# A change to a kernel

A Trainium2 kernel in Tile for eight cores. Each change is traced through the code before it is run; then its result is given, and at the end why.

## The inputs

From the reference program:

~~~python
D_MODEL = 1024
BATCH = 1
SEQ = 512
DEPTH = 1
GRID_W = 64
CTX_LEN = 256
N_HEADS = 8
QK_NOPE_DIM = 64
QK_ROPE_DIM = 32
V_HEAD_DIM = 64
Q_LORA_RANK = 384
KV_LORA_RANK = 256
ROPE_THETA = 10000.0
CONV_DIM = 512
CONV_WIDTH = 3
D_FF = 2816
Q_BLOCK = 128
EPS = 1e-6
ATTN_DIM = N_HEADS * V_HEAD_DIM
KV_END = KV_LORA_RANK
KR_END = KV_END + QK_ROPE_DIM
Q_END = KR_END + Q_LORA_RANK
CX_END = Q_END + CONV_DIM
CB_END = CX_END + CONV_DIM
CC_END = CB_END + CONV_DIM
GA_END = CC_END + D_MODEL
GC_END = GA_END + D_MODEL
IN_COLS = GC_END
kernel_name = 'hybrid_mla_shortconv_convffn_dit_block'
_drawn_inputs = setup_float32
def setup_float32(seed: int = 0) -> dict:
    key = jax.random.key(0)
    ks = jax.random.split(key, 24)
    L, D = DEPTH, D_MODEL
    def nrm(k, shape, fan_in, gain=1.0):
        return jax.random.normal(k, shape, jnp.float32) * (gain * fan_in ** -0.5)
    def norm_gain(k, shape):
        return 1.0 + 0.05 * jax.random.normal(k, shape, jnp.float32)
    def bias(k, shape):
        return 0.02 * jax.random.normal(k, shape, jnp.float32)
    return {
        'x': jax.random.normal(ks[0], (BATCH, SEQ, D), jnp.float32),
        'c': jax.random.normal(ks[1], (BATCH, D), jnp.float32),
        'ctx': jax.random.normal(ks[2], (BATCH, CTX_LEN, D), jnp.float32),
        'c_ctx': jax.random.normal(ks[3], (D,), jnp.float32),
        'w_ada': nrm(ks[4], (L, D, 6 * D), D, 0.5),
        'b_ada': bias(ks[5], (L, 6 * D)),
        'norm1_g': norm_gain(ks[6], (L, D)),
        'w_in': nrm(ks[7], (L, D, IN_COLS), D),
        'q_norm_g': norm_gain(ks[8], (L, Q_LORA_RANK)),
        'kv_norm_g': norm_gain(ks[9], (L, KV_LORA_RANK)),
        'w_uq': nrm(ks[10], (L, Q_LORA_RANK, N_HEADS * (QK_NOPE_DIM + QK_ROPE_DIM)), Q_LORA_RANK),
        'w_ukv': nrm(ks[11], (L, KV_LORA_RANK, N_HEADS * (QK_NOPE_DIM + V_HEAD_DIM)), KV_LORA_RANK),
        'conv_w': nrm(ks[12], (L, CONV_WIDTH, CONV_DIM), CONV_WIDTH),
        'conv_b': bias(ks[13], (L, CONV_DIM)),
        'w_attn_out': nrm(ks[14], (L, ATTN_DIM, D), ATTN_DIM),
        'w_conv_out': nrm(ks[15], (L, CONV_DIM, D), CONV_DIM),
        'w_o': nrm(ks[16], (L, D, D), D),
        'norm2_g': norm_gain(ks[17], (L, D)),
        'w_up': nrm(ks[18], (L, D, 2 * D_FF), D),
        'ffn_conv_w': nrm(ks[19], (L, CONV_WIDTH, 2 * D_FF), CONV_WIDTH),
        'ffn_conv_b': bias(ks[20], (L, 2 * D_FF)),
        'w_down': nrm(ks[21], (L, D_FF, D), D_FF),
        'final_g': norm_gain(ks[22], (D,)),
    }
def setup_float32(seed=0):
    import zlib
    import numpy as np
    out = dict(_drawn_inputs(seed))
    spreads = {}
    factors = {'ctx': 8.0,
     'c_ctx': 4.159,
     'norm1_g': 3.045,
     'q_norm_g': 8.0,
     'kv_norm_g': 8.0,
     'w_uq': 4.16,
     'conv_b': 26.147,
     'norm2_g': 3.579,
     'ffn_conv_b': 8.0}
    for name, (base, spread) in spreads.items():
        noise = np.random.default_rng([zlib.crc32(name.encode()), seed]).standard_normal(out[name].shape)
        drawn = base * np.exp(spread * noise) if base else spread * noise
        out[name] = __import__('jax').numpy.asarray(drawn.astype(out[name].dtype))
    for name, factor in factors.items():
        out[name] = (out[name] * factor).astype(out[name].dtype)
    return out
def setup_inputs():
    return {k: jnp.asarray(v).astype(jnp.bfloat16) for k, v in setup_float32(0).items()}
~~~

## The kernel

This version passes the check below.

~~~python
import contextlib
import numpy as np
import ml_dtypes
from concourse import bass, mybir
from concourse.libnrt import PhysicalAddress, get_dma_mask_from_physical
from concourse.replica_groups import logical_to_physical_core_id
AF = mybir.ActivationFunctionType
ALU = mybir.AluOpType
AX = mybir.AxisListType
BF = mybir.dt.bfloat16
F32 = mybir.dt.float32
R8 = ("core_a", "core_b", "hbm")
GROUPS = [list(range(8))]
EPS = 1e-6
def input_shard_spec():
    return {
        "w_ada": (None, R8, None),
        "c": (None, R8),
        "c_ctx": (R8,),
        "ctx": (None, R8, None),
        "conv_w": (None, None, R8),
        "conv_b": (None, R8),
        "w_down": (None, R8, None),
    }
def rope_tables():
    t = np.arange(512)
    inv = 10000.0 ** (-np.arange(0, 16, 2, dtype=np.float64) / 16)
    ang = np.stack([(t // 64)[:, None] * inv, (t % 64)[:, None] * inv], axis=1)
    cos = np.repeat(np.cos(ang)[:, :, None, :], 2, axis=2).reshape(512, 32)
    sin = np.sin(ang)
    sgn = np.stack([-sin, sin], axis=2).reshape(512, 32)
    tab = np.zeros((8, 128, 160))
    for r in range(8):
        own = slice(64 * r, 64 * r + 64)
        tab[r, 0:64, 0:64] = 1.0
        tab[r, 64:96, 0:64] = cos[own].T
        tab[r, 96:128, 0:64] = sgn[own].T
        tab[r, :, 0:64] *= 96 ** -0.5
        tab[r, 0:32, 64:128] = cos[own].T
        tab[r, 32:64, 64:128] = sgn[own].T
        tab[r, 0:32, 128:160] = 1.0
    dup = np.zeros((64, 128))
    for i in range(64):
        dup[i, 64 + i % 32] = 1.0
        dup[i, 96 + i % 32] = 1.0
    return tab.reshape(1024, 160), dup
def kernel(tc, ins, outs):
    nc = tc.nc
    out = outs[0]
    pid = nc.partition_id()
    tab_np, dup_np = rope_tables()
    tab_d = nc.inline_tensor(tab_np.astype(np.float32), name="ropetab")
    dup_d = nc.inline_tensor(dup_np.astype(np.float32), name="krdup")
    id_d = nc.inline_tensor(np.eye(128).astype(ml_dtypes.bfloat16), name="ident")
    V, S, T, G = nc.vector, nc.scalar, nc.tensor, nc.gpsimd
    def after(a, b):
        tc.add_manual_dep(a.ins, b.ins.name,
                          mybir.DependencyInfo(mybir.DependencyClass.Sync, mybir.DependencyReason.DATA),
                          reason="order of issue")
    state = {"next": 0}
    def exchange(*parts):
        cc, first = state["cc"], state["next"]
        state["next"] += len(parts)
        incs = [cc.remote_dma_broadcast_einops(d, s, remote_sem=cc.sems[first + i], **{form: pat})
                for i, (d, s, form, pat) in enumerate(parts)]
        def arrive(which=range(len(parts))):
            for i in which:
                cc.wait_inc(cc.sems[first + i], incs[i], acquire=[parts[i][0]])
        return arrive
    with tc.manual_schedule(engines={mybir.EngineType.SP, mybir.EngineType.PE, mybir.EngineType.DVE, mybir.EngineType.Activation, mybir.EngineType.Pool}), tc.sbuf_pool(name="sb", bufs=1) as sb, \
            contextlib.ExitStack() as stack, contextlib.ExitStack() as links:
        pools = [stack.enter_context(tc.tile_pool(name="ps", bufs=1, space=bass.MemoryType.PSUM)), 4]
        def big(name, rows=128):
            return pools[0].tile([rows, 1024], F32, name=name, tag="big", bufs=2)
        def bank(name, dt=F32):
            return pools[0].tile([128, 512 if dt == F32 else 1024], dt, name=name, tag="bank", bufs=pools[1])
        def st(shape, name, dt=BF, **kw):
            return sb.tile(shape, dt, name=name, **kw)
        xr = st([96, 1024], "xr")
        ada = st([128, 6144], "ada", tag="ada")
        ccol = st([128, 2], "ccol")
        ident = st([128, 128], "ident_sb")
        prm = st([80, 128], "prm")
        wmk = st([128, 8, 320], "wmk")
        wmq = st([128, 8, 384], "wmq")
        loc = st([128, 160], "loc", F32)
        dup = st([64, 128], "dup", F32)
        wuq = st([128, 3, 768], "wuq")
        wukv = st([128, 2, 1024], "wukv")
        wc = st([128, 8, 3, 64], "wc")
        wg = st([128, 8, 2, 128], "wg")
        cw = st([8, 352], "cw")
        cw2 = st([4, 64], "cw2")
        wao = st([128, 4, 1024], "wao", tag="wao")
        wco = st([128, 4, 1024], "wco")
        wo = st([128, 8, 1024], "wo")
        wup = st([128, 8, 704], "wup", tag="fall1")
        wdn = st([128, 3, 1024], "wdn")
        w_in = ins["w_in"][0].rearrange("(k p) f -> p k f", p=128)
        w_up = ins["w_up"][0].rearrange("(k p) f -> p k f", p=128)
        x = ins["x"][0]
        sy = nc.sync.dma_start
        G.dma_start(out=xr[64:96], in_=ins["ctx"][0])
        G.dma_start(out=prm[0:48], in_=ins["b_ada"].rearrange("o (t f) -> (o t) f", f=128))
        G.dma_start(out=prm[48:56], in_=ins["norm1_g"].rearrange("o (t f) -> (o t) f", f=128))
        sy(out=ccol[:, 0:1], in_=ins["c"][:].rearrange("o p -> p o"))
        sy(out=ccol[:, 1:2], in_=ins["c_ctx"][:].unsqueeze(1))
        sy(out=ada[:, 0:1024], in_=ins["w_ada"][0][:, 0:1024])
        sy(out=ada[:, 1024:2048], in_=ins["w_ada"][0][:, 1024:2048])
        sy(out=ident[:], in_=id_d[:])
        sy(out=xr[0:64], in_=x[bass.ds(pid * 64, 64), :])
        sy(out=wmk[:, 0:4, 0:288], in_=w_in[:, 0:4, 0:288])
        sy(out=wmk[:, 4:8, 0:288], in_=w_in[:, 4:8, 0:288])
        w_ukv = ins["w_ukv"][0].rearrange("(k p) f -> p k f", p=128)
        dmy = st([1, 8], "dmy", F32)
        allp_a = st([128, 8, 32], "allp_a", F32)
        allp_b = st([128, 8, 8], "allp_b", F32)
        allp_d = st([128, 8, 16], "allp_d", F32)
        allp_c = st([128, 8, 8], "allp_c", F32)
        hall = st([128, 8, 8, 64], "hall", tag="fall0")
        KT = st([128, 8, 96], "KT")
        qT = st([128, 8, 64], "qT")
        vv = st([96, 8, 64], "vv")
        zall = st([128, 8, 64], "zall")
        gall = [st([128, 8, 64], f"gall{j}") for j in range(2)]
        oall = st([128, 8, 64], "oall")
        hfa = [st([128, 8, 2, 64], f"hfa{j}") for j in range(4)]
        rv = [st([128, 8, n, 64], f"rcv{q}") for q, n in enumerate((2, 2, 2, 1, 1))]
        state["cc"] = links.enter_context(tc.collective(
            replica_groups=GROUPS, sems=6, shared_outs=[t[:] for t in (allp_a, hall, KT, qT, vv)]))
        for p0, g in ((72, ins["q_norm_g"]), (75, ins["kv_norm_g"]), (56, ins["norm2_g"])):
            v = g.rearrange("o (t f) -> (o t) f", f=128)
            G.dma_start(out=prm[p0:p0 + v.shape[0]], in_=v)
        G.dma_start(out=prm[64:72], in_=ins["final_g"].rearrange("(t f) -> t f", f=128))
        G.dma_start(out=cw2[0:3], in_=ins["conv_w"][0])
        G.dma_start(out=cw2[3:4], in_=ins["conv_b"][:])
        def table(i, func):
            S.activation(dmy[:, i:i + 1], epst[0:1], func)
        ones = st([128, 128], "ones")
        epst = st([128, 1], "epst", F32)
        zer = st([128, 512], "zer")
        pr = st([64, 514], "pr")
        V.memset(zer[:], 0.0)
        V.memset(ones[:], 1.0)
        V.memset(epst[:], EPS)
        V.memset(pr[:, 0:1], 0.0)
        V.memset(pr[:, 513:514], 0.0)
        wcount = [0]
        def warm(n):
            wcount[0] += 1
            b = bank(f"warm{wcount[0]}")
            for i in range(n):
                T.matmul(b[:], zer[:, 0:128], zer[:], start=True, stop=True)
        warm(9)
        ch = st([128, 2], "ch", F32)
        ce = st([128, 2], "ce", F32)
        scf = st([128, 2], "scf", F32)
        schl = st([128, 2, 2], "schl")
        V.tensor_scalar(ch[:], ccol[:], -1.0, 80.0, ALU.mult, ALU.min)
        S.activation(ce[:], ch[:], AF.Exp)
        table(0, AF.Sqrt)
        V.tensor_scalar(ce[:], ce[:], 1.0, None, ALU.add)
        V.reciprocal(ce[:], ce[:])
        V.tensor_tensor(scf[:], ce[:], ccol[:], ALU.mult)
        V.tensor_copy(schl[:, 0], scf[:])
        V.tensor_tensor(schl[:, 1], scf[:], schl[:, 0], ALU.subtract)
        def mod_part(name, t0, n, nv, allp):
            mp = bank("mp_" + name)
            for t in range(n):
                for j in range(nv):
                    last = T.matmul(mp[:, nv * t:nv * t + nv], ada[:, (t0 + t) * 128:(t0 + t + 1) * 128], schl[:, j, 0:nv], start=(j == 0), stop=(j == nv - 1))
            return mp, n, nv, allp, name, last
        def mod_send(mp, n, nv, allp, name, last):
            part = st([128, nv * n], "part_" + name, F32)
            red = st([128, n, nv], "red_" + name, F32)
            trig = V.tensor_copy(part[:], mp[:, 0:nv * n])
            send = lambda: exchange((allp[:], part[:], "repeat", "R p f -> S p R f"))
            return send, lambda: V.tensor_reduce(red[:].rearrange("p t v -> p (t v)"), allp[:].rearrange("p r f -> p f r"), AX.X, ALU.add), red, trig
        mp_a = mod_part("a", 0, 16, 2, allp_a)
        last_a = mp_a[-1]
        send_a, reduce_a, red, _ = mod_send(*mp_a)
        arrive_a = send_a()
        after(sy(out=wmq[:], in_=w_in[:, :, 288:672]), last_a)
        sy(out=wukv[:], in_=w_ukv)
        sy(out=wuq[:], in_=ins["w_uq"][0].rearrange("(k p) f -> p k f", p=128))
        sy(out=loc[:], in_=tab_d[bass.ds(pid * 128, 128), :])
        sy(out=dup[:], in_=dup_d[:])
        fw = ins["ffn_conv_w"][0]
        fb = ins["ffn_conv_b"]
        for j in range(2):
            G.dma_start(out=cw[4 * j:4 * j + 3], in_=fw[:, bass.ds(pid * 352 + 2816 * j, 352)])
            G.dma_start(out=cw[4 * j + 3:4 * j + 4], in_=fb[:, bass.ds(pid * 352 + 2816 * j, 352)])
        junk = st([96, 1024], "junk")
        rsx = st([96, 1], "rsx", F32)
        dgh = st([96, 2, 96], "dgh")
        S.activation(junk[:], xr[:], AF.Square, scale=1.0 / 32, accum_out=rsx[:])
        S.activation(rsx[:], rsx[:], AF.Sqrt, bias=epst[0:96])
        V.reciprocal(rsx[:], rsx[:])
        V.tensor_scalar(dgh[:, 0], ident[0:96, 0:96], rsx[:], None, ALU.mult)
        V.scalar_tensor_tensor(dgh[:, 1], ident[0:96, 0:96], rsx[:], dgh[:, 0], ALU.mult, ALU.subtract)
        warm(2)
        xo = bank("xo", BF)
        xoT = st([128, 8, 64], "xoT")
        for k in range(8):
            T.transpose(xo[:, k * 64:(k + 1) * 64], xr[0:64, k * 128:(k + 1) * 128], ident[0:64, 0:64])
        pc = st([128, 80], "pc", F32)
        pt = bank("pt_prm", BF)
        T.transpose(pt[:, 0:56], prm[0:56, :], ident[0:56, 0:56])
        V.tensor_copy(pc[:, 0:56], pt[:, 0:56])
        warm(4)
        ptx = [big("ptx0"), big("ptx1")]
        for k in range(8):
            c0 = 96 * (k % 4)
            for j in range(2):
                T.matmul(ptx[k // 4][:, c0:c0 + 96], xr[:, k * 128:(k + 1) * 128], dgh[:, j], start=(j == 0), stop=(j == 1))
        warm(6)
        px = [ptx[j][:, 0:384].rearrange("p (k t) -> p k t", t=96) for j in range(2)]
        for h in range(2):
            S.copy(wmk[:, :, 288:320].rearrange("p k (a h j) -> p k a h j", a=2, h=2)[:, :, :, h],
                   wmk[:, :, 256:288].rearrange("p k (a h j) -> p k a h j", a=2, h=2)[:, :, :, 1 - h])
        arrive_a()
        reduce_a()
        modu = st([128, 2, 8, 2], "modu", F32)
        V.tensor_tensor(modu[:].rearrange("p c t v -> p (c t) v"), red[:],
                        pc[:, 0:16].unsqueeze(2).broadcast_to([128, 16, 2]), ALU.add)
        a1 = st([128, 8, 2], "a1", F32)
        V.scalar_tensor_tensor(a1[:], modu[:, 1], 1.0, pc[:, 48:56].unsqueeze(2).broadcast_to([128, 8, 2]), ALU.add, ALU.mult)
        hl = st([128, 8, 96], "hl")
        xnT = st([128, 8, 64], "xnT", F32)
        xcT = st([128, 8, 32], "xcT", F32)
        hct = st([128, 8, 32], "hct", F32)
        sls = [slice(0, 4), slice(4, 8)]
        for j in range(2):
            V.tensor_tensor(xnT[:, sls[j]], px[j][:, :, 0:64], a1[:, sls[j], 0:1].broadcast_to([128, 4, 64]), ALU.mult)
            S.copy(xcT[:, sls[1 - j]], px[1 - j][:, :, 64:96])
            G.tensor_tensor(hct[:, sls[1 - j]], xcT[:, sls[1 - j]], a1[:, sls[1 - j], 1:2].broadcast_to([128, 4, 32]), ALU.mult)
        for j in range(2):
            mh = V.tensor_tensor(hl[:, sls[j], 0:64], xnT[:, sls[j]], modu[:, 0, sls[j], 0:1].broadcast_to([128, 4, 64]), ALU.add)
            G.tensor_tensor(hl[:, sls[1 - j], 64:96], hct[:, sls[1 - j]], modu[:, 0, sls[1 - j], 1:2].broadcast_to([128, 4, 32]), ALU.add)
        hall_in = exchange((hall[:], hl[:, :, 0:64], "repeat", "R p k t -> S p R k t"))
        V.tensor_copy(xoT[:].rearrange("p k t -> p (k t)"), xo[:, 0:512])
        for j in (2, 0):
            l = sy(out=wc[:, :, j, :], in_=w_in[:, :, bass.ds(pid * 64 + 672 + 512 * j, 64)])
            if j == 2:
                after(l, mh)
        lk = [bank("lk0"), bank("lk1")]
        lq = bank("lq")
        regions = [(lk[0], wmk, 0, 128, 0, 96), (lk[1], wmk, 128, 128, 0, 96), (lq, wmk, 256, 64, 192, 96),
                   (lq, wmq, 0, 128, 0, 64), (lq, wmq, 128, 128, 64, 64), (lq, wmq, 256, 128, 128, 64)]
        for kk in (range(4, 8), range(4)):
            for lp, w, c0, m, o0, n in regions[:2]:
                for k in kk:
                    T.matmul(lp[0:m, o0:o0 + n], w[:, k, c0:c0 + m], hl[:, k, 0:n], start=(k == 4), stop=(k == 3))
        pt2 = bank("pt_prm2", BF)
        T.transpose(pt2[:, 0:77], prm[0:77, :], ident[0:77, 0:77])
        V.tensor_copy(pc[:, 56:77], pt2[:, 56:77])
        for lp, w, c0, m, o0, n in regions[2:]:
            for k in range(8):
                T.matmul(lp[0:m, o0:o0 + n], w[:, k, c0:c0 + m], hl[:, k, 0:n], start=(k == 0), stop=(k == 7))
        sqk = st([128, 192], "sqk")
        sqq = st([128, 192], "sqq")
        krt = st([64, 96], "krt", F32)
        chi = st([128, 384], "chi")
        clo = st([128, 384], "clo")
        groups = [(lk[0], 0, 96, 75, 0), (lk[1], 0, 96, 76, 96), (lq, 0, 64, 72, 192), (lq, 64, 64, 73, 256), (lq, 128, 64, 74, 320)]
        def lows(which):
            for lp, i0, n, g, o0 in which:
                V.scalar_tensor_tensor(clo[:, o0:o0 + n], lp[:, i0:i0 + n], pc[:, g:g + 1], chi[:, o0:o0 + n], ALU.mult, ALU.subtract)
        wuq2 = st([128, 3, 8, 128], "wuq2")
        wq4 = wuq[:].rearrange("p k (n d) -> p k n d", d=96)
        def widen(k, copy, copy2):
            copy(wuq2[:, k, :, 0:96], wq4[:, k])
            for h in range(2):
                copy2(wuq2[:, k, :, 96:128].rearrange("p n (a h j) -> p n a h j", a=2, h=2)[:, :, :, h],
                      wq4[:, k, :, 64:96].rearrange("p n (a h j) -> p n a h j", a=2, h=2)[:, :, :, 1 - h])
        for lp, i0, n, g, o0 in groups[:2]:
            V.tensor_scalar(chi[:, o0:o0 + n], lp[:, i0:i0 + n], pc[:, g:g + 1], None, ALU.mult)
        lows(groups[:2])
        for k in range(2):
            S.activation(sqk[:, 96 * k:96 * k + 96], lk[k][:, 0:96], AF.Square, scale=1.0 / 16)
        for lp, i0, n, g, o0 in groups[2:]:
            S.activation(chi[:, o0:o0 + n], lp[:, i0:i0 + n], AF.Copy, scale=pc[:, g:g + 1])
        S.activation(sqq[:], lq[:, 0:192], AF.Square, scale=384 ** -0.5)
        widen(0, V.tensor_copy, V.tensor_copy)
        widen(1, V.tensor_copy, S.copy)
        lows(groups[2:])
        V.tensor_tensor(krt[:], lq[0:64, 192:288], loc[0:64, 64:160], ALU.mult)
        sp = bank("sp")
        for k in range(2):
            T.matmul(sp[:, 0:96], ones[:], sqk[:, 96 * k:96 * k + 96], start=(k == 0), stop=(k == 1))
        for k in range(2):
            T.matmul(sp[0:96, 96:97], sqk[:, 96 * k:96 * k + 96], ones[:, 0:1], start=(k == 0), stop=(k == 1))
        rsb = st([128, 160], "rsb", F32)
        rst = st([96, 1], "rst", F32)
        krs = st([128, 96], "krs")
        S.activation(rsb[:, 0:96], sp[:, 0:96], AF.Sqrt, bias=epst[:])
        S.activation(rst[:], sp[0:96, 96:97], AF.Sqrt, bias=epst[0:96])
        widen(2, G.tensor_copy, G.tensor_copy)
        tq = st([128, 64], "tq", F32)
        kp = big("kp")
        for h in range(8):
            c0 = 512 * (h // 4) + 96 * (h % 4)
            i = 0
            for cs in (chi, clo):
                for k in range(2):
                    T.matmul(kp[0:64, c0:c0 + 96], wukv[:, k, h * 128:h * 128 + 64], cs[:, 96 * k:96 * k + 96], start=(i == 0), stop=(i == 3))
                    i += 1
        sp2 = bank("sp2")
        for k in range(3):
            T.matmul(sp2[:, 0:64], ones[:], sqq[:, 64 * k:64 * k + 64], start=(k == 0), stop=(k == 2))
        S.activation(rsb[:, 96:160], sp2[:, 0:64], AF.Sqrt, bias=epst[:])
        table(1, AF.Tanh)
        qp = bank("qp")
        for h in range(8):
            i = 0
            for cs in (chi, clo):
                for k in range(3):
                    T.matmul(qp[:, h * 64:h * 64 + 64], wuq2[:, k, h, :], cs[:, 192 + 64 * k:256 + 64 * k], start=(i == 0), stop=(i == 5))
                    i += 1
        krp = bank("krp")
        T.matmul(krp[:, 0:96], dup[:], krt[:], start=True, stop=True)
        S.copy(krs[64:128, :], krp[64:128, 0:96])
        vp = bank("vp")
        for k in range(2):
            T.matmul(vp[0:96, :].rearrange("p (h d) -> p h d", d=64), chi[:, 96 * k:96 * k + 96],
                     wukv[:, k, :].rearrange("p (h d) -> p h d", d=128)[:, :, 64:128], start=(k == 0), stop=(k == 1))
        kl = st([64, 8, 96], "kl")
        V.reciprocal(rst[:], rst[:])
        V.reciprocal(rsb[:, 0:96], rsb[:, 0:96])
        V.reciprocal(rsb[:, 96:160], rsb[:, 96:160])
        G.tensor_tensor(tq[:], loc[:, 0:64], rsb[:, 96:160], ALU.mult)
        for j in range(2):
            gk = V.tensor_tensor(kl[:, 4 * j:4 * j + 4, :], kp[0:64, 512 * j:512 * j + 384].rearrange("p (h t) -> p h t", t=96),
                            rsb[0:64, 0:96].unsqueeze(1).broadcast_to([64, 4, 96]), ALU.mult)
        vl = st([96, 8, 64], "vl")
        gv = S.activation(vl[:].rearrange("p h d -> p (h d)"), vp[0:96, :], AF.Copy, scale=rst[:])
        ql = st([128, 8, 64], "ql")
        mq = V.tensor_tensor(ql[:], qp[:].rearrange("p (h t) -> p h t", t=64), tq[:].unsqueeze(1).broadcast_to([128, 8, 64]), ALU.mult)
        kv_in = exchange((KT[0:64], kl[:], "rearrange", "R p S t -> S p R t"),
                         (KT[64:128], krs[64:128, :], "repeat", "R p t -> S p R t"),
                         (qT[:], ql[:], "rearrange", "R p S t -> S p R t"),
                         (vv[:], vl[:], "rearrange", "R p S t -> S p R t"))
        hall_in()
        kv_in()
        links.close()
        state["next"] = 0
        state["cc"] = links.enter_context(tc.collective(
            replica_groups=GROUPS, sems=5, shared_outs=[t[:] for t in (allp_b, zall, *gall, oall)]))
        V2 = st([128, 6, 64], "V2")
        for a in range(4):
            G.tensor_copy(V2[32 * a:32 * a + 32, 4:6, :], vv[64:96].rearrange("p (r a) d -> p r a d", a=4)[:, :, a])
        chain = [sy(out=wc[:, :, 1, :], in_=w_in[:, :, bass.ds(pid * 64 + 1184, 64)]),
                 sy(out=wg[:], in_=w_in[:, :, bass.ds(pid * 256 + 2208, 256)].rearrange("p k (c f) -> p k c f", c=2))]
        wao_d = ins["w_attn_out"][0].rearrange("(k p) f -> p k f", p=128)
        wco_d = ins["w_conv_out"][0].rearrange("(k p) f -> p k f", p=128)
        wo_d = ins["w_o"][0].rearrange("(k p) f -> p k f", p=128)
        def loads(w, d, n):
            for j in range(0, w.shape[1], n):
                chain.append(sy(out=w[:, j:j + n], in_=d[:, j:j + n]))
        loads(wco, wco_d, 1)
        def ada_load(c0, c1):
            return sy(out=ada[:, c0:c1], in_=ins["w_ada"][0][:, c0:c1])
        chain.append(ada_load(2048, 3072))
        loads(wao, wao_d, 1)
        for k in (0, 2, 4, 6):
            chain.append(sy(out=wo[:, k:k + 1], in_=wo_d[:, k:k + 1]))
        after(chain[0], gv)
        for i in range(4, len(chain)):
            after(chain[i], chain[i - (4 if i < len(chain) - 4 else 3)])
        h2 = hall[:].rearrange("p r k t -> p k r t")
        sbg = st([64, 512], "sbg")
        sx = st([64, 512], "sx")
        gt = st([128, 2, 512], "gt")
        zT = st([64, 8, 64], "zT")
        widths = (128, 128, 96, 128, 128, 96)
        cols = (0, 128, 256, 352, 480, 608)
        pw = bank("pw", BF)
        T.transpose(pw[0:64, 32:36], cw2[:], ident[0:4, 0:4])
        for j in range(3):
            T.transpose(pw[0:widths[j], j * 8:j * 8 + 8], cw[:, cols[j]:cols[j] + widths[j]], ident[0:8, 0:8])
        w2c = st([64, 4], "w2c", F32)
        V.tensor_copy(w2c[:], pw[0:64, 32:36])
        fc = st([128, 3, 8], "fc", F32)
        for k in range(3):
            V.tensor_copy(fc[0:widths[k], k, :], pw[0:widths[k], k * 8:k * 8 + 8])
        cp = bank("cp")
        def cproj(k0, k1):
            for k in range(k0, k1):
                T.matmul(cp[0:64, :].rearrange("p (r t) -> p r t", t=64), wc[:, k, 2, :], h2[:, k], start=(k == 0), stop=(k == 7))
        cproj(0, 4)
        Q2 = qT[:].rearrange("p r t -> p (r t)")
        nmx = st([128, 4], "nmx", F32)
        sm = st([128, 4], "sm", F32)
        rsm = st([128, 4], "rsm", F32)
        oT = st([64, 8, 64], "oT")
        Ps, ss, PTs = {}, {}, {}
        def scores(t):
            s = big(f"s{t}")
            for n0, k0, n in ((0, 0, 64), (512, 64, 32)):
                T.matmul(s[:, n0:n0 + 8 * n].rearrange("p (r t) -> p r t", t=n), Q2[:, t * 128:(t + 1) * 128],
                         KT[:, :, k0:k0 + n], start=True, stop=True)
            ss[t] = s
        def soft(t):
            s = ss[t]
            V.reduce_max(nmx[:, t:t + 1], s[:, 0:768], AX.X, negate=True)
            Ps[t] = st([128, 768], "P", tag="P", bufs=3)
            S.activation(Ps[t][:], s[:, 0:768], AF.Exp, bias=nmx[:, t:t + 1], accum_out=sm[:, t:t + 1])
        def xproj(half):
            if half == 0:
                gps["x"] = bank("xp")
            for k in range(4 * half, 4 * half + 4):
                T.matmul(gps["x"][:].rearrange("p (r t) -> p r t", t=64), wc[:, k, 0:2, :].rearrange("p j f -> p (j f)"), h2[:, k], start=(k == 0), stop=(k == 7))
        cz = st([64, 512], "cz", F32)
        def zmul():
            V.tensor_tensor(pr[:, 1:513], gps["x"][0:64, :], sx[:], ALU.mult)
            S.copy(sbg[:], gps["x"][64:128, :])
        def zstep(i):
            if i == 0:
                S.activation(cz[:], pr[:, 0:512], AF.Identity, scale=w2c[:, 0:1], bias=w2c[:, 3:4])
            elif i < 3:
                V.scalar_tensor_tensor(cz[:], pr[:, i:i + 512], w2c[:, i:i + 1], cz[:], ALU.mult, ALU.add)
            else:
                G.tensor_tensor(zT[:].rearrange("p s t -> p (s t)"), cz[:], sbg[:], ALU.mult)
                return exchange((zall[0:64], zT[:], "rearrange", "R p S t -> S p R t"))
        gps = {}
        def gate(j, half):
            if half == 0:
                gps[j] = bank(f"gp{j}")
            for k in range(4 * half, 4 * half + 4):
                T.matmul(gps[j][:].rearrange("p (r t) -> p r t", t=64), wg[:, k, j, :], h2[:, k], start=(k == 0), stop=(k == 7))
            if half:
                return S.activation(gt[:, j, :], gps[j][:], AF.Tanh, scale=0.5)
        def diag(t):
            V.reciprocal(rsm[:, t:t + 1], sm[:, t:t + 1])
            dgs[t] = st([128, 128], "dg", tag="dg", bufs=2)
            V.tensor_scalar(dgs[t][:], ident[:], rsm[:, t:t + 1], None, ALU.mult)
        def flip(t):
            PTs[t] = st([128, 6, 128], "PT", tag="PT", bufs=2)
            for j in range(2):
                pjs[t, j] = bank(f"p{j}_{t}")
                for k in range(4 - 2 * j):
                    T.matmul(pjs[t, j][:, k * 128:(k + 1) * 128], Ps[t][:, (4 * j + k) * 128:(4 * j + k + 1) * 128], dgs[t][:], start=True, stop=True)
        def take(t):
            V.tensor_copy(PTs[t][:, 0:4].rearrange("p k q -> p (k q)"), pjs[t, 0][:])
            S.copy(PTs[t][:, 4:6].rearrange("p k q -> p (k q)"), pjs[t, 1][:, 0:256])
        def values(t):
            ops[t] = bank(f"op{t}")
            for k in range(6):
                T.matmul(ops[t][0:64, 0:128], V2[:, k, :], PTs[t][:, k, :], start=(k == 0), stop=(k == 5))
        def put(t):
            return V.tensor_copy(oT[:, 2 * t:2 * t + 2].rearrange("p s t -> p (s t)"), ops[t][0:64, 0:128])
        dgs, pjs, ops = {}, {}, {}
        scores(0)
        scores(1)
        cproj(4, 8)
        soft(0)
        S.copy(sx[:], cp[0:64, :])
        soft(1)
        xproj(0)
        diag(0)
        flip(0)
        scores(2)
        take(0)
        for two in range(2):
            S.copy(V2[64 * two:64 * two + 64, 0:4, :], vv[0:64].rearrange("p (r two) d -> p r two d", two=2)[:, :, two])
        diag(1)
        xproj(1)
        soft(2)
        flip(1)
        take(1)
        values(0)
        put(0)
        scores(3)
        zmul()
        diag(2)
        zstep(0)
        soft(3)
        gate(0, 0)
        flip(2)
        take(2)
        values(1)
        put(1)
        gate(0, 1)
        g0_in = exchange((gall[0][:], gt[:, 0, :], "rearrange", "R p (S t) -> S p R t"))
        diag(3)
        zstep(1)
        gate(1, 0)
        zstep(2)
        z_in = zstep(3)
        flip(3)
        take(3)
        values(2)
        put(2)
        values(3)
        lo = put(3)
        o_in = exchange((oall[0:64], oT[:], "rearrange", "R p S t -> S p R t"))
        gg = gate(1, 1)
        mp_b = mod_part("b", 16, 8, 1, allp_b)
        g1_in = exchange((gall[1][:], gt[:, 1, :], "rearrange", "R p (S t) -> S p R t"))
        dtap = st([96, 3, 128], "dtap")
        chain = [sy(out=wo[:, k:k + 1], in_=wo_d[:, k:k + 1]) for k in (1, 3, 5, 7)]
        after(chain[0], lo)
        after(chain[2], gg)
        for j in range(3, 5):
            chain.append(ada_load(1024 * j, 1024 * j + 1024))
        def wup_load(j):
            return sy(out=wup[:, :, 352 * j:352 * j + 352], in_=w_up[:, :, bass.ds(pid * 352 + 2816 * j, 352)])
        wup_load(1)
        def paired(a):
            return a[:].rearrange("p (r two) t -> p r two t", two=2)
        z_in()
        V.tensor_copy(paired(zall)[64:128, :, 0], paired(zall)[0:64, :, 1])
        send_b, reduce_b, red2, _ = mod_send(*mp_b)
        arrive_b = send_b()
        g0_in()
        o_in()
        g1_in()
        arrive_b()
        links.close()
        state["next"] = 0
        state["cc"] = links.enter_context(tc.collective(
            replica_groups=GROUPS, sems=6, shared_outs=[t[:] for t in (allp_d, allp_c, *hfa)]))
        for k in range(3):
            G.tensor_scalar(dtap[:, k, :], ident[0:96, :], fc[0:96, 2, k:k + 1], None, ALU.mult)
        modl = st([128, 32], "modl", F32)
        g1h = st([128, 8], "g1h", F32)
        a2 = st([128, 8], "a2", F32)
        yc = bank("yc")
        for m in range(8):
            for k in range(4):
                T.matmul(yc[:, m * 64:m * 64 + 64], wco[:, k, m * 128:(m + 1) * 128], zall[:, 2 * k, :], start=(k == 0), stop=(k == 3))
        t2 = st([128, 8, 64], "t2")
        def par(a, j):
            return a.rearrange("p (r c) t -> p r c t", c=2)[:, :, j]
        S.copy(paired(oall)[64:128, :, 0], paired(oall)[0:64, :, 1])
        table(2, AF.Sqrt)
        ya = [bank("ya0"), bank("ya1")]
        t1 = st([128, 8, 64], "t1")
        for j in range(2):
            for m in range(j, 8, 2):
                for k in range(4):
                    T.matmul(ya[j][:, (m // 2) * 64:(m // 2) * 64 + 64], wao[:, k, m * 128:(m + 1) * 128], oall[:, 2 * k, :], start=(k == 0), stop=(k == 3))
        def t2_mul(j):
            V.scalar_tensor_tensor(par(t2[:], j), gall[j][:, 4:8], 1.0, par(yc[:].rearrange("p (m t) -> p m t", t=64), j), ALU.add, ALU.mult)
        def t1_mul(j):
            V.scalar_tensor_tensor(par(t1[:], j), gall[j][:, 0:4], 1.0,
                                   ya[j][:, 0:256].rearrange("p (m t) -> p m t", t=64), ALU.add, ALU.mult)
        def t1_add(j):
            V.tensor_tensor(par(t1[:], j), par(t1[:], j), par(t2[:], j), ALU.add)
        t2_mul(0)
        t1_mul(0)
        t2_mul(1)
        t1_add(0)
        t1_mul(1)
        t1_add(1)
        warm(2)
        reduce_b()
        V.tensor_tensor(modl[:, 0:8], red2[:, :, 0], pc[:, 16:24], ALU.add)
        V.tensor_scalar(g1h[:], modl[:, 0:8], 0.5, None, ALU.mult)
        x1T = st([128, 8, 64], "x1T", F32)
        sq1 = st([128, 8, 64], "sq1")
        xa = st([128, 8, 64], "xa", F32)
        groups = ((0, 4), (4, 7), (7, 8))
        wps = [bank(f"wp{j}") for j in range(3)]
        def wo_part(m0, m1, wp, k):
            for m in range(m0, m1):
                T.matmul(wp[:, (m - m0) * 64:(m - m0) * 64 + 64], wo[:, k, m * 128:(m + 1) * 128], t1[:, k, :], start=(k == 0 and m == m0), stop=(k == 7 and m == m1 - 1))
        for k in (0, 2, 4, 6, 1, 3):
            for (m0, m1), wp in zip(groups, wps):
                wo_part(m0, m1, wp, k)
        for (m0, m1), wp in zip(groups, wps):
            for k in (5, 7):
                wo_part(m0, m1, wp, k)
        def x1_scale(m0, m1, wp):
            sl, n = slice(m0, m1), m1 - m0
            V.tensor_tensor(x1T[:, sl], wp[:, 0:64 * n].rearrange("p (m t) -> p m t", t=64), g1h[:, sl].unsqueeze(2).broadcast_to([128, n, 64]), ALU.mult)
        def x1_add(m0, m1, wp):
            sl, n = slice(m0, m1), m1 - m0
            V.tensor_tensor(x1T[:, sl], x1T[:, sl], xoT[:, sl], ALU.add)
            S.activation(sq1[:, sl], x1T[:, sl], AF.Square, scale=1.0 / 32)
        gw = [(m0, m1, wp) for (m0, m1), wp in zip(groups, wps)]
        x1_scale(*gw[0])
        x1_scale(*gw[1])
        x1_add(*gw[0])
        x1_scale(*gw[2])
        x1_add(*gw[1])
        x1_add(*gw[2])
        send_d, reduce_d, red4, pd = mod_send(*mod_part("d", 24, 16, 1, allp_d))
        arrive_d = send_d()
        after(wup_load(0), pd)
        arrive_d()
        warm(2)
        ssp = bank("ssp")
        for k in range(8):
            T.matmul(ssp[:, 0:64], ones[:], sq1[:, k, :], start=(k == 0), stop=(k == 7))
        warm(12)
        rs2 = st([128, 64], "rs2", F32)
        S.activation(rs2[:], ssp[:, 0:64], AF.Sqrt, bias=epst[:])
        table(4, AF.Silu)
        reduce_d()
        V.reciprocal(rs2[:], rs2[:])
        hf = st([128, 8, 64], "hf")
        V.tensor_tensor(modl[:, 8:24], red4[:, :, 0], pc[:, 24:40], ALU.add)
        def h2_norm(j):
            sl = slice(2 * j, 2 * j + 2)
            V.tensor_tensor(xa[:, sl], x1T[:, sl], rs2[:].unsqueeze(1).broadcast_to([128, 2, 64]), ALU.mult)
        h2_norm(0)
        V.scalar_tensor_tensor(a2[:], modl[:, 16:24], 1.0, pc[:, 56:64], ALU.add, ALU.mult)
        for j in range(4):
            if j < 3:
                h2_norm(j + 1)
            k = 2 * j
            S.activation(hf[:, k + 1], xa[:, k + 1], AF.Identity, scale=a2[:, k + 1:k + 2], bias=modl[:, 9 + k:10 + k])
            lh = V.tensor_scalar(hf[:, k], xa[:, k], a2[:, k:k + 1], modl[:, 8 + k:9 + k], ALU.mult, ALU.add)
        hf_in = exchange(*[(hfa[j][:], hf[:, 2 * j:2 * j + 2], "repeat", "R p k t -> S p R k t") for j in range(4)])
        hf_in()
        after(ada_load(5120, 6144), lh)
        after(sy(out=wdn[:, 0:2, :], in_=ins["w_down"][0][0:256].rearrange("(k p) f -> p k f", p=128)), lh)
        sy(out=wdn[0:96, 2, :], in_=ins["w_down"][0][256:352])
        stack.close()
        pools[:] = [stack.enter_context(tc.tile_pool(name="ps2", bufs=1, space=bass.MemoryType.PSUM)), 8]
        act = st([128, 3, 512], "act")
        ups = {}
        def up_part(i, j, q):
            w, c0 = widths[i], cols[i + 3 * j]
            if q == 0:
                ups[i, j] = bank(f"up{i}_{j}")
            for k in range(2):
                T.matmul(ups[i, j][0:w, :].rearrange("p (r t) -> p r t", t=64), wup[:, 2 * q + k, c0:c0 + w],
                         hfa[q][:, :, k, :], start=(q == 0 and k == 0), stop=(q == 3 and k == 1))
        upad = st([96, 514], "upad")
        V.memset(upad[:, 0:1], 0.0)
        V.memset(upad[:, 513:514], 0.0)
        fall = [st([64, 8, 256], f"fall{j}", tag=tag) for j, tag in enumerate(("fall0", "wuq", "wao", "wco"))]
        for f in fall:
            G.memset(f[:].bitcast(F32), 0.0)
        x1h = st([128, 128], "x1h")
        x1l = st([128, 128], "x1l")
        x1e = x1T[:, 6:8, :].rearrange("p c t -> p (c t)")
        G.tensor_copy(x1h[:], x1e)
        G.tensor_tensor(x1l[:], x1e, x1h[:], ALU.subtract)
        dgf = st([128, 8, 128], "dgf")
        G.tensor_tensor(dgf[:], ident[:].unsqueeze(1).broadcast_to([128, 8, 128]), pc[:, 64:72].unsqueeze(2).broadcast_to([128, 8, 128]), ALU.mult)
        cvs = {}
        cv = {}
        def tap(i, j):
            w, f0 = widths[i], 4 * j
            cv[i, j] = st([128, 512], "cv", F32, tag=f"cv{j}", bufs=2)
            cvs[i, j] = st([128, 512], "cvb", tag=f"cvb{j}", bufs=2)
            S.activation(cv[i, j][0:w, :], ups[i, j][0:w, :], AF.Identity, scale=fc[0:w, i, f0 + 1:f0 + 2], bias=fc[0:w, i, f0 + 3:f0 + 4])
        def left(i, j):
            w, f0 = widths[i], 4 * j
            c = cv[i, j]
            V.scalar_tensor_tensor(c[0:w, 1:512], ups[i, j][0:w, 0:511], fc[0:w, i, f0:f0 + 1], c[0:w, 1:512], ALU.mult, ALU.add)
            G.tensor_copy(cvs[i, j][0:w, 511:512], c[0:w, 511:512])
        def right(i, j):
            w, f0 = widths[i], 4 * j
            V.scalar_tensor_tensor(cvs[i, j][0:w, 0:511], ups[i, j][0:w, 1:512], fc[0:w, i, f0 + 2:f0 + 3], cv[i, j][0:w, 0:511], ALU.mult, ALU.add)
        gsx = {}
        def silu(i):
            w = widths[i]
            gsx[i] = st([128, 512], "gs", tag="gs", bufs=2)
            if i < 2:
                S.activation(gsx[i][0:w, :], cvs[i, 0][0:w, :], AF.Silu)
            else:
                gc = bank("gc")
                for k in range(3):
                    T.matmul(gc[0:w, :], dtap[0:w, k, 0:w], upad[0:w, k:k + 512], start=(k == 0), stop=(k == 2))
                S.activation(gsx[i][0:w, :], gc[0:w, :], AF.Silu, bias=fc[0:w, i, 3:4])
        def gated(i):
            w = widths[i]
            V.tensor_tensor(act[0:w, i, :], cvs[i, 1][0:w, :], gsx[i][0:w, :], ALU.mult)
        dps = {}
        part = st([128, 8, 512], "dpart", tag="ada")
        def down(c, ks):
            if c not in dps:
                dps[c] = bank(f"dp{c}")
            for k in ks:
                w = widths[k]
                T.matmul(dps[c][:], wdn[0:w, k, c * 128:(c + 1) * 128], act[0:w, k, :], start=(k == 0), stop=(k == 2))
        for q in range(3):
            up_part(0, 1, q)
            up_part(0, 0, q)
        up_part(0, 1, 3)
        tap(0, 1)
        up_part(0, 0, 3)
        mp_c = mod_part("c", 40, 8, 1, allp_c)
        tap(0, 0)
        left(0, 1)
        left(0, 0)
        send_c, reduce_c, red3, _ = mod_send(*mp_c)
        arrive_c = send_c()
        arrive_c()
        right(0, 1)
        right(0, 0)
        silu(0)
        for q in range(4):
            up_part(1, 1, q)
        tap(1, 1)
        left(1, 1)
        gated(0)
        for q in range(4):
            up_part(1, 0, q)
        tap(1, 0)
        right(1, 1)
        left(1, 0)
        for q in range(4):
            up_part(2, 1, q)
        tap(2, 1)
        right(1, 0)
        silu(1)
        reduce_c()
        V.tensor_tensor(modl[:, 24:32], red3[:, :, 0], pc[:, 40:48], ALU.add)
        left(2, 1)
        gated(1)
        right(2, 1)
        links.close()
        state["next"] = 0
        state["cc"] = links.enter_context(tc.collective(
            replica_groups=GROUPS, sems=5, shared_outs=[t[:] for t in rv]))
        for q in range(4):
            up_part(2, 0, q)
        S.copy(upad[:, 1:513], ups[2, 0][0:96, :])
        for c in range(4):
            down(c, (0,))
        silu(2)
        table(5, AF.Sqrt)
        gated(2)
        pieces = ((0, 2), (2, 4), (4, 6), (6, 7), (7, 8))
        def evac(c):
            if c % 2:
                S.activation(part[:, c, :], dps[c][:], AF.Copy, scale=modl[:, 24 + c:25 + c])
            else:
                V.tensor_scalar(part[:, c, :], dps[c][:], modl[:, 24 + c:25 + c], None, ALU.mult)
        for c in range(4, 7):
            down(c, (0,))
        down(0, (1,))
        down(1, (1,))
        for c in range(7):
            down(c, (2,) if c < 2 else (1, 2))
            evac(c)
        hd = [bank("dp7a"), bank("dp7b")]
        for j in range(2):
            for k in range(3):
                w = widths[k]
                T.matmul(hd[j][:, 0:256], wdn[0:w, k, 896:1024], act[0:w, k, 256 * j:256 * j + 256], start=(k == 0), stop=(k == 2))
        V.tensor_scalar(part[:, 7, 0:256], hd[0][:, 0:256], modl[:, 31:32], None, ALU.mult)
        S.activation(part[:, 7, 256:512], hd[1][:, 0:256], AF.Copy, scale=modl[:, 31:32])
        rv_in = exchange(*[(rv[q][:], part[:, a:b], "rearrange", "R p c (S t) -> S p R c t") for q, (a, b) in enumerate(pieces)])
        rv_in()
        x2b = st([128, 8, 64], "x2b")
        sq2 = st([128, 8, 64], "sq2")
        nsp = bank("nsp")
        ot = [bank(f"ot{c}") for c in range(4)]
        where = ((0, 0), (1, 0), (0, 1), (1, 1), (2, 0), (3, 0), (2, 1), (3, 1))
        def turn(c):
            b, o = where[c]
            T.matmul(ot[b][0:64, o * 128:(o + 1) * 128], x2b[:, c, :], dgf[:, c, :], start=(o == 0), stop=(o == 1))
        def sums(c):
            T.matmul(nsp[0:64, 0:1], sq2[:, c, :], ones[:, 0:1], start=(c == 0), stop=(c == 7))
        fps = [bank(f"fp{hh}") for hh in range(3)]
        groups = (((0, 1), 0, 4), ((2,), 4, 2), ((3, 4), 6, 2))
        for hh, (qs, c0, n) in enumerate(groups):
            fp = fps[hh]
            if hh == 1:
                T.matmul(fps[2][:, 0:128], ident[:], x1h[:], start=True, stop=False)
                T.matmul(fps[2][:, 0:128], ident[:], x1l[:], start=False, stop=False)
            for q in qs:
                a, b = pieces[q]
                if q == 1:
                    red3 = st([128, 64], "red3", F32)
                    V.tensor_reduce(red3[:], rv[1][:, :, 1, :].rearrange("p r t -> p t r"), AX.X, ALU.add)
                    b -= 1
                for r in range(8):
                    T.matmul(fp[:, 64 * (a - c0):64 * (b - c0)], ident[:], rv[q][:, r, 0:b - a].rearrange("p c t -> p (c t)"),
                             start=(r == 0 and hh < 2), stop=(r == 7 and (hh < 2 or q == qs[-1])))
            sl = slice(c0, c0 + n)
            xs = x2b[:, sl, :]
            if hh == 2:
                S.activation(sq2[:, sl, :].rearrange("p c t -> p (c t)"), fp[:, 0:64 * n], AF.Square, scale=1.0 / 32)
                V.tensor_copy(xs.rearrange("p c t -> p (c t)"), fp[:, 0:64 * n])
            else:
                m = 3 if hh == 0 else n
                V.tensor_tensor(x2b[:, c0:c0 + m, :].rearrange("p c t -> p (c t)"), fp[:, 0:64 * m], x1T[:, c0:c0 + m, :].rearrange("p c t -> p (c t)"), ALU.add)
                if hh == 0:
                    V.tensor_tensor(x2b[:, 3, :], red3[:], x1T[:, 3, :], ALU.add)
                S.activation(sq2[:, sl, :], xs, AF.Square, scale=1.0 / 32)
        for c in range(6):
            sums(c)
        turn(0)
        sums(6)
        sums(7)
        for c in range(1, 8):
            turn(c)
        rs3 = st([64, 1], "rs3", F32)
        S.activation(rs3[:], nsp[0:64, 0:1], AF.Sqrt, bias=epst[0:64])
        V.reciprocal(rs3[:], rs3[:])
        fin = [st([64, 256], f"fin{j}") for j in range(4)]
        for j in range(4):
            b, o = 2 * (j // 2), 128 * (j % 2)
            V.tensor_scalar(fin[j][:, 0:128], ot[b][0:64, o:o + 128], rs3[:], None, ALU.mult)
            S.activation(fin[j][:, 128:256], ot[b + 1][0:64, o:o + 128], AF.Copy, scale=rs3[:])
        links.close()
        with tc.collective(replica_groups=GROUPS, shared_outs=[f[:] for f in fall], sems=4) as cc:
            for arm in tc.SwitchCoreId([mybir.EngineType.Pool]):
                rank = arm.logical % 8
                chip = arm.logical - rank
                root = logical_to_physical_core_id(chip, arm.node_id_4)
                dst = PhysicalAddress.from_phys(root, node_id=arm.node_id_4)
                for j in range(4):
                    cc.remote_dma(fall[j][:, rank, :], fin[j][:], remote_sem=cc.sems[j], pid=dst.pnc,
                                  routing_id=dst.rid, dma_engine_mask=get_dma_mask_from_physical(arm.pa.phys, root))
                if rank == 0:
                    masks = [get_dma_mask_from_physical(logical_to_physical_core_id(chip + r, arm.node_id_4), root) for r in range(8)]
                    total = sum(bin(m).count("1") for m in masks)
                    for j in range(4):
                        cc.wait_inc(cc.sems[j], total, acquire=[fall[j][:]])
        for j in range(4):
            sy(out=out[0].rearrange("(r p) f -> p r f", p=64)[:, :, 256 * j:256 * j + 256], in_=fall[j][:])
~~~

## The check

Each version is built for the chip and then run in the instruction-level simulator with its race detector on. The run must end, and the outputs must be finite and agree with the reference within bounds. A version can fail by a data race, a semaphore race, a deadlock, NaN or inf, wrong values, a read of memory that it has not written, or a refusal by the build. The simulator fills memory that was never written with NaN and refuses most reads of bytes that still belong to an earlier tile. Tile gives a tile its slot at its first write; tiles of one tag take their slots in the order in which the code first writes them, while other ready work may be reordered; a deadlock over slots is found when the kernel is built.

## Change 1, to the kernel above

~~~diff
--- before.py
+++ after.py
@@ -143,6 +143,9 @@
         V.memset(zer[:], 0.0)
         V.memset(ones[:], 1.0)
         V.memset(epst[:], EPS)
+        ve = st([64, 1], "ve", F32)
+        mhalf = st([64, 1], "mhalf", F32)
+        V.memset(mhalf[:], -0.5)
         V.memset(pr[:, 0:1], 0.0)
         V.memset(pr[:, 513:514], 0.0)
         wcount = [0]
@@ -724,7 +727,6 @@
         for c in range(4):
             down(c, (0,))
         silu(2)
-        table(5, AF.Sqrt)
         gated(2)
         pieces = ((0, 2), (2, 4), (4, 6), (6, 7), (7, 8))
         def evac(c):
@@ -793,8 +795,8 @@
         for c in range(1, 8):
             turn(c)
         rs3 = st([64, 1], "rs3", F32)
-        S.activation(rs3[:], nsp[0:64, 0:1], AF.Sqrt, bias=epst[0:64])
-        V.reciprocal(rs3[:], rs3[:])
+        G.tensor_scalar(ve[:], nsp[0:64, 0:1], EPS, None, ALU.add)
+        G.tensor_tensor(rs3[:], ve[:], mhalf[:], ALU.pow)
         fin = [st([64, 256], f"fin{j}") for j in range(4)]
         for j in range(4):
             b, o = 2 * (j // 2), 128 * (j % 2)
~~~

### Trace

1. The diff, hunk by hunk.
   - Hunk 1 adds two SBUF tiles from `sb`, `ve` and `mhalf`, each [64, 1] fp32, and `V.memset(mhalf[:], -0.5)` between the memsets of `epst` and `pr`.
   - Hunk 2 removes `table(5, AF.Sqrt)`, an ACTIVATE that wrote `dmy[:, 5:6]` from `epst[0:1]`.
   - Hunk 3 replaces the Sqrt ACTIVATE on `nsp[0:64, 0:1]` and the Vector reciprocal with `G.tensor_scalar(ve[:], nsp[0:64, 0:1], EPS, None, ALU.add)` and `G.tensor_tensor(rs3[:], ve[:], mhalf[:], ALU.pow)`.

2. Hunk 1, the new tiles. `mhalf` is written in full over partitions 0 to 63 by the memset, long before its one read in hunk 3. The writer is on Vector and the reader on GpSimd; Tile derives that cross-engine wait from the tile accesses. `ve` has no early write; its first writer is the `G.tensor_scalar`. The names are distinct, so the default tags do not join another tile's slots. Growth is two small columns, and no PSUM tag changes. Nothing fails here.

3. Hunk 2, the removed table load. Does anything wait on it or read `dmy[:, 5:6]`? `dmy` is written by `table(i, func)` only and no line reads it. The removed call carries no increment named in the code and no `after`. Its purpose was to bring the Sqrt set in early. After the change no Sqrt ACTIVATE follows `silu(2)`; the remaining Scalar functions are Copy and Square, which do not need that preload. The Trainium skill's ScalarE page says the back end puts a load before every activation that needs one. The removal is closed for correctness.

4. Hunk 3, arithmetic. The original is rs3 = 1 / sqrt(nsp + EPS). The replacement is ve = nsp + 1e-6, then ve to the power -0.5. `sums(c)` accumulates `sq2` against `ones` over c = 0..7, start at c = 0, stop at c = 7, with squares scaled by 1/32, so column 0 holds the mean square over 1024. The base is positive, so the power is finite. In `tensor_tensor` the order is in0 = `ve`, in1 = `mhalf`, which gives base and exponent in the intended order. The values would agree.

5. Hunk 3, where the first operand lives. `nsp = bank("nsp")`, and `bank` is `pools[0].tile([128, 512 ...])`. At that point `stack.close()` has run and `pools[:]` holds `tc.tile_pool(name="ps2", bufs=1, space=bass.MemoryType.PSUM)`. So `nsp[0:64, 0:1]` is a PSUM access. The instruction is issued through `G`, and `V, S, T, G = nc.vector, nc.scalar, nc.tensor, nc.gpsimd` makes it GpSimd explicitly, not an engine left for Tile to choose.

6. Is a GpSimd read of PSUM legal for a single column? The Trainium skill's page on PSUM states that GpSimd can neither read nor write PSUM, and that any GpSimd op with a PSUM operand fails the back end's verifier. No size exception is given. The engine is fixed by the call, so nothing reroutes the instruction to Vector.

7. Do other GpSimd lines in the file read PSUM, which would contradict this? `G.tensor_tensor(hct...)` reads `xcT`, an SBUF tile that `S.copy(xcT..., px[1 - j]...)` filled from PSUM first. `G.tensor_tensor(tq...)` reads `loc` and `rsb`. `G.tensor_tensor(zT...)` reads `cz` and `sbg`, the latter evacuated by `S.copy(sbg[:], gps["x"]...)`. `G.tensor_copy(cvs..., c...)` reads `cv`, in SBUF. `widen(2, G.tensor_copy, ...)` reads `wuq`. `G.tensor_tensor(dgf...)` reads `ident` and `pc`. Each GpSimd operand is in SBUF, and PSUM data is carried over by Scalar or Vector first. The new line is the only exception.

8. The remaining instruction, `G.tensor_tensor(rs3[:], ve[:], mhalf[:], ALU.pow)`, has all three operands in SBUF over the same partitions 0 to 63. It reads `ve` right after the Pool instruction that writes it; each Q7 core handles the same 16 partitions in both, and Tile tracks the dependency. Whether GpSimd offers `pow` the Trainium skill does not say. `rs3` is then read by Vector and Scalar in the `fin` loop, ordered by tile dependencies.

9. Weighing. The arithmetic, the dropped preload and the new tiles leave no fault. The PSUM operand on `G.tensor_scalar` is an operand the engine cannot reach; it is static, independent of the schedule, and met while the kernel is being built, before any value or race could appear. The forecast is a refusal by the build at that instruction.

Verdict before the run: the build refuses it (chance of passing: 4 in 100).

### Result

The version was refused by the build.

~~~text
ValueError: I-1293 (InstTensorScalarPtr): ins[0], tensor 'nsp_1217', is in PSUM, which the Pool engine (nc.gpsimd) cannot read or write, and the compiler refuses it. Issue this instruction on nc.vector or nc.scalar, or give it a tensor in SBUF
~~~

## Trying a fix

Steps 5 and 6 found it: the message's `ins[0]`, `nsp_1217`, is the PSUM bank `nsp` read by `G.tensor_scalar(ve[:], nsp[0:64, 0:1], EPS, None, ALU.add)`, and I-1293 is that instruction. It needs an engine that reaches PSUM.

~~~diff
--- before.py
+++ after.py
@@ -796,5 +796,5 @@
             turn(c)
         rs3 = st([64, 1], "rs3", F32)
-        G.tensor_scalar(ve[:], nsp[0:64, 0:1], EPS, None, ALU.add)
+        V.tensor_scalar(ve[:], nsp[0:64, 0:1], EPS, None, ALU.add)
         G.tensor_tensor(rs3[:], ve[:], mhalf[:], ALU.pow)
         fin = [st([64, 256], f"fin{j}") for j in range(4)]
~~~

Vector may read `nsp` in PSUM and writes `ve` in SBUF, so the GpSimd power has only SBUF operands. Tile orders the hop from Vector to GpSimd and back to the `fin` loop. No tile or bank is added. The remaining risk is the second line, hidden until now: `ALU.pow` in `G.tensor_tensor` might be refused, or its accuracy might miss the bounds. The positive base and the exponent -0.5 make that unlikely. Chance of passing: 88 in 100.

The patched version passed the check.

The pass confirms that the add on Vector and the `pow` left on GpSimd build and give values within bounds; the patched version was not run on a chip. The patch removes the fault, since no GpSimd instruction reads `nsp` any more, and gives up only the add's place on GpSimd. "It needs an engine that reaches PSUM" is too narrow: the message also allows "a tensor in SBUF".

## Why change 1 failed

GpSimd has no access to PSUM, for an operand of any size. The message states the rule and names no exception by size. An instruction issued through `G` keeps that engine, so none of its operands may be in PSUM.

Before the change the same column was read by `S.activation(rs3[:], nsp[0:64, 0:1], AF.Sqrt, bias=epst[0:64])`, on Scalar, which may read PSUM.

On a chip. The build refuses this version, so no program exists and nothing reaches a chip.

The trace in hindsight. Steps 5 and 6 decided it, and step 7's comparison holds: the other GpSimd compute lines take SBUF tiles, with PSUM data first carried over by Scalar or Vector. Step 8 left open whether GpSimd offers `pow`; the patched version keeps `G.tensor_tensor(rs3[:], ve[:], mhalf[:], ALU.pow)` and passes, so the check accepts it and its values. That pass also agrees with step 3 on the removed `table(5, AF.Sqrt)` and step 4 on the arithmetic, though no run tested either alone.

To carry over. When an instruction is moved to GpSimd, trace each operand back to the pool that allocated it: one operand in PSUM, even a single column, makes the build refuse the kernel.
